# A change to a kernel

A Trainium2 kernel in raw Bass. Each change is traced through the code before it is run; then its result is given, and at the end why.

## The inputs

From the reference program:

~~~python
D_MODEL = 1024
BATCH = 1
SEQ = 512
DEPTH = 1
DEC_BATCH = 8
DEC_SEQ = 8
PAST_LEN = 4096
PAGE_SIZE = 128
PLE_DIM = 256
MIX_WIDTH = D_MODEL
MLSTM_WIDTH = MIX_WIDTH // 2
MLSTM_HEADS = 4
MLSTM_DH = MLSTM_WIDTH // MLSTM_HEADS
MLSTM_CHUNK = 64
POOL_WIDTH = MIX_WIDTH - MLSTM_WIDTH
POOL_WINDOWS = (2, 4, 8, 16)
POOL_GROUPS = len(POOL_WINDOWS)
POOL_GDIM = POOL_WIDTH // POOL_GROUPS
POOL_BUF = max(POOL_WINDOWS) - 1
IN_COLS = 4 * MLSTM_WIDTH + 2 * MLSTM_HEADS + POOL_WIDTH
N_EXPERTS = 64
TOP_K = 8
N_EXPERT_GROUPS = 8
TOPK_GROUPS = 4
EXPERT_FF = 256
SHARED_FF = 256
ROUTED_SCALE = 2.5
MOE_BLOCK = 1024
NORM_EPS = 1e-6
kernel_name = "hymba_mlstm_pool_moe_ple_step"
~~~

The reference program's inputs, by name, type and shape:

~~~text
x_prompt: float32 [1, 512, 1024]
x_sample: float32 [8, 8, 1024]
p_prompt: float32 [1, 1, 512, 256]
p_sample: float32 [1, 8, 8, 256]
state_C: float32 [1, 8, 4, 128, 128]
state_n: float32 [1, 8, 4, 128]
state_m: float32 [1, 8, 4]
state_pool: float32 [1, 8, 15, 512]
norm_mix_g: float32 [1, 1024]
w_in: float32 [1, 1024, 2568]
b_igate: float32 [1, 4]
b_fgate: float32 [1, 4]
head_norm_g: float32 [1, 512]
w_pool: float32 [1, 4, 128, 128]
pool_scale: float32 [1, 512]
w_out: float32 [1, 1024, 1024]
norm_ffn_g: float32 [1, 1024]
router_w: float32 [1, 1024, 64]
router_bias: float32 [1, 64]
ex_w1: float32 [1, 64, 1024, 256]
ex_w3: float32 [1, 64, 1024, 256]
ex_w2: float32 [1, 64, 256, 1024]
sh_w1: float32 [1, 1024, 256]
sh_w3: float32 [1, 1024, 256]
sh_w2: float32 [1, 256, 1024]
norm_ple_g: float32 [1, 1024]
w_ple_gate: float32 [1, 1024, 1024]
w_ple_proj: float32 [1, 256, 1024]
final_norm_g: float32 [1024]
~~~

## The kernel

This version passes the check below. Parts that the changes do not touch are left out, as marked.

~~~python
from contextlib import ExitStack
import concourse.bass as bass
from concourse import mybir
F32 = mybir.dt.float32
I32 = mybir.dt.int32
BF16 = mybir.dt.bfloat16
ALU = mybir.AluOpType
ACT = mybir.ActivationFunctionType
AX = mybir.AxisListType
P = 128
EPS = 1e-6
NEG = -1e30
# ... lines 13 to 77 left out
    return [NT - 1] + list(range(NT - 1))
def expert_steps(kinds):
    steps, p = [], 0
    for kind in kinds:
        if kind == "S":
            steps.append(("S", (p,), 0))
            p += 1
        elif kind == "Q":
            steps.append(("Q", (p, p + 1), 0))
            p += 2
        else:
            steps += [("P", (p, p + 1), 0), ("P", (p + 2, p + 1), 1), ("P", (p + 3, p + 1), 2)]
            p += 4
    return steps
def decoder_step(nc, x_prompt, x_sample, p_prompt, p_sample, state_C, state_n, state_m, state_pool,
                 norm_mix_g, w_in, b_igate, b_fgate, head_norm_g, w_pool, pool_scale, w_out,
                 norm_ffn_g, router_w, router_bias, ex_w1, ex_w3, ex_w2, sh_w1, sh_w3, sh_w2,
                 norm_ple_g, w_ple_gate, w_ple_proj, final_norm_g,
                 y_prompt, y_sample, C_prompt, n_prompt, m_prompt, pool_prompt,
                 C_sample, n_sample, m_sample, pool_sample):
    _, SEQ, DM = x_prompt.shape
    NB, DS, _ = x_sample.shape
    H = state_C.shape[2]
    NE = ex_w1.shape[1]
    FF = ex_w1.shape[3]
    PLE = p_prompt.shape[3]
    R = state_pool.shape[2]
    NP_ = SEQ // P
    NT = NP_ + 1
    NS = NB * DS
    T = SEQ + NS
    TH = T // 2
    TAIL = tail_order(NT)
    KT = DM // P
    MW = H * P
    DE = P + 1
    ROWS = [P] * NP_ + [NS]
    SEGP = R + SEQ
    SEGS = R + DS
    EXT = SEGP + NB * SEGS
    NG = 8
    K = 8
# ... lines 120 to 132 stand in the diff
        for p in places:
            ENDS[p] = n
    REFILL = {n: [] for n in range(HS)}
    holds = {HOMES[p]: p for p in range(5)}
    for p in range(5, HP + 5):
        was = holds[HOMES[p % HP]]
        REFILL[ENDS[was]].append(p)
        holds[HOMES[p % HP]] = p if p < HP else p - HP
    assert sorted(ENDS) == list(range(HP)) and sum(map(len, REFILL.values())) == HP
    LANES = {"S": 4, "P": 3, "Q": 2}
    SHARED_ORDER = [0, 1, NP_, 2, 3]
    NY = 2 * NP_ + 1
    SECOND = {10: (0, 1, 2), 21: (3,), 22: (4, 5), 33: (6, 7, 8)}
    assert [n for j in sorted(SECOND) for n in SECOND[j]] == list(range(NY))
    TE = NE + 7
    assert (SEQ, NS, DM, H, NE, FF, PLE, R) == (512, 64, 1024, 4, 64, 256, 256, 15)
    STORES = 1 + 1 + NB + 2 + 1 + NB + 2
    BLK = [0]
    for j in range(NP_):
        BLK.append(BLK[-1] + SEQ - P * j)
    ctx = ExitStack()
    with ctx:
        def sb(name, shape, dt=F32):
            return ctx.enter_context(nc.sbuf_tensor(name, shape, dt))
        def sem(name):
            return ctx.enter_context(nc.semaphore(name))
        def tok(i):
            return slice(P * i, P * i + ROWS[i])
        xs_dram = nc.dram_tensor("xs_dram", [T, DM], F32).ap()
        m_dram = nc.dram_tensor("m_dram", [H, SEQ], F32).ap()
        xs_quarter = xs_dram.rearrange("t (q n) -> (t q) n", q=4)
        y_dram = nc.dram_tensor("y_dram", [K * T + 2, DM], F32).ap()
        x = sb("x", [P, NT, DM])
        xT = sb("xT", [P, KT, T])
        mixpj = sb("mixpj", [P, NT * DM])
        mixT = mixpj[:, 0:KT * T].rearrange("p (c t) -> p c t", t=T)
        proj = mixpj[:, :].rearrange("p (i n) -> p i n", n=DM)
        ring = sb("ring", [P, 2, KT * 512])
        g_a = sb("g_a", [P, DM])
        wide = sb("wide", [P, 2 * DM])
        junk, g_b = wide[:, 0:DM], wide[:, DM:2 * DM]
        m_bc = [g_b[:, SEQ * b:SEQ * b + SEQ] for b in range(2)]
        ident = sb("ident", [P, P])
        tri = sb("tri", [P, P])
        before = sb("before", [P, P], BF16)
# ... lines 178 to 212 left out
        def ex(n):
            return carve("experts", n)[0]
# ... lines 215 to 276 left out
        rcnt = mx(H * 16).rearrange("p (g n) -> p g n", n=16)
        rcnt_i = mx(H * 16).bitcast(I32).rearrange("p (g n) -> p g n", n=16)
        kw = over(d_at, 2 * MW).rearrange("p (b j d) -> p b j d", j=NP_, d=P)
        kws = over(c_at, 2 * P).rearrange("p (h d) -> p h d", d=P)
        wp_raw, wp_at = carve("mixer", H * P)
        wp = wp_raw.rearrange("p (g d) -> p g d", d=P)
        Ds = over(wp_at, H * NS).rearrange("p (h t) -> p h t", t=NS)[0:NS]
        PTs = over(wp_at + H * NS, H * NS).rearrange("p (h t) -> p h t", t=NS)[0:NS]
        Cp = over(q_at + 2 * MW, H * DE).rearrange("p (h e) -> p h e", e=DE)
        n0nat = over(c_at + MW + H * NS, P)[0:NB * H, :]
        nout = over(c_at + MW + H * NS + P, 2 * P)[0:NB * H, :]
        pp_raw, pp_at = carve("mixer", 2 * MW)
        ppo = pp_raw[0:R, 0:MW]
        pso = pp_raw[0:NS, MW:2 * MW]
        low = [pp_raw[:, TH * m:TH * m + TH] for m in range(2)]
        fac = mx(6 * NT * H).rearrange("p (k i h) -> p k i h", i=NT, h=H)
        ha = over(q_at, 2 * MW).rearrange("p (b n) -> p b n", n=MW)
        WORDS = 2 * KT * FF
        homes = [ex(WORDS + 2 * DM) for _ in range(2)]
        xT_flat = xT[:, :, :].rearrange("p c t -> p (c t)")
        w13 = [ring[:, 0, :]] + [t[:, 0:WORDS] for t in homes] + [xT_flat[:, 0:WORDS], mixpj[:, 0:WORDS]]
        w13 = [t.rearrange("p (w c f) -> p w c f", w=2, f=FF) for t in w13]
        w2s = [ring[:, 1, 0:2 * DM], ring[:, 1, 2 * DM:4 * DM]] + [t[:, WORDS:] for t in homes] + [wide[:, :]]
        w2s = [t.rearrange("p (c n) -> p c n", n=DM) for t in w2s]
        NC = 5 * NT
        xgT_raw, xgT_at = carve("experts", 2 * DM)
        xgT = [xgT_raw[:, DM * k:DM * k + DM].rearrange("p (c t) -> p c t", t=P) for k in range(2)]
        np_w = ex(NE)[0:1, :]
        ex(2 * K * DM - TE * NC - used["experts"])
        table = ex(TE * NC).rearrange("p (e c) -> p e c", c=NC)
        tmod = table[:, :, 0:NT]
        tquo = table[:, :, NT:2 * NT]
        tpick = table[:, :, 2 * NT:NC].bitcast(BF16).rearrange("p e (i c) -> p e i c", c=6)
        xg = [ex(DM) for _ in range(2)]
        lower = ex(NG * NG).rearrange("p (a b) -> p a b", b=NG)
        top = ex(NT * K).rearrange("p (i k) -> p i k", k=K)
        ids, key_col, rank_col = (ex(1)[0:NE, :] for _ in range(3))
        revs = ex(NE)[0:NE, :]
        sh_at = anat_at - 2 * KT * FF
        assert used["experts"] <= sh_at and sh_at >= nb_at + H * DE
        og = [arena[:, sh_at + DM * k:sh_at + DM * k + DM] for k in range(2)]
        sw13 = arena[:, sh_at:anat_at].rearrange("p (w c f) -> p w c f", w=2, f=FF)
        ex(anat_at - used["experts"])
# ... lines 320 to 326 stand in the diff
        valq = [ex(NT * 4 * 6 // 2).bitcast(BF16).rearrange("p (i a c) -> p i a c", a=4, c=6) for _ in range(2)]
        picked = ex(4 * 6).rearrange("p (a c) -> p a c", c=6)
        colsx = ex(NC)
# ... lines 330 to 339 stand in the diff
        selb = ex(NT * NE // 2).bitcast(BF16).rearrange("p (i e) -> p i e", e=NE)
        sc_, bi_, t1_ = (g_a[:, NT * NE * k:NT * NE * (k + 1)].rearrange("p (i e) -> p i e", e=NE) for k in range(3))
        place_i, quo_i, mod_i = (t.bitcast(I32) for t in (sc_, bi_, t1_))
        rbias = g_a[:, 3 * NT * NE:3 * NT * NE + NE]
        sw2 = arena[:, sh_at + 2 * DM:sh_at + 4 * DM].rearrange("p (c n) -> p c n", n=DM)
        ptile = [xg[1][:, PLE * i:PLE * i + PLE] for i in range(NP_)] + [xgT_raw[:, 0:PLE]]
        sel_at = DM // 2
        t2_, sel_, gt_ = (xgT_raw[:, sel_at + NT * NE * k:sel_at + NT * NE * (k + 1)].rearrange("p (i e) -> p i e", e=NE)
                          for k in range(3))
        gs_ = xgT_raw[:, sel_at + 3 * NT * NE:sel_at + 3 * NT * NE + 8 * NT * NG].rearrange(
            "p (k i g) -> p k i g", i=NT, g=NG)
        assert sel_at + 3 * NT * NE + 8 * NT * NG <= 2 * DM and KT * (T + NE) <= NT * DM
        assert xgT_at + sel_at >= v_at and xgT_at + 2 * DM <= nb_at and NP_ * PLE <= DM and PLE <= sel_at
        hTs = [mixpj[:, WORDS + 2 * P * i:WORDS + 2 * P * (i + 1)] for i in range(3)] + [
            xT_flat[:, WORDS:WORDS + 2 * P], mixpj[:, WORDS + 6 * P:WORDS + 6 * P + 2 * NS]]
        hTs = [t.rearrange("p (c t) -> p c t", c=2) for t in hTs]
        rw = mixpj[:, KT * T:KT * T + KT * NE].rearrange("p (c e) -> p c e", e=NE)
        QS = NB * (NS + DS)
        qws = [xT_flat[:, QS * h:QS * h + QS] for h in range(H)]
        qwd = xT_flat[:, 0:H * QS].rearrange("p (h b s) -> p h b s", h=H, s=NS + DS)[:, :, :, 0:DS]
        w_pj = arena[:, sh_at + 2 * DM:sh_at + 4 * DM].rearrange("p (c h n) -> p c h n", c=2, h=2)
        pTp = g_a[:, 0:2 * SEQ].rearrange("p (c t) -> p c t", t=SEQ)
        pTs = pTs_raw[:, :].rearrange("p (c t) -> p c t", t=NS)
        def pT(i):
            return pTp[:, :, P * i:P * i + P] if i < NP_ else pTs
        place32 = [c[:, 0:NT] for c in cols]
        placeq = [c[:, NT:2 * NT] for c in cols]
        pick6 = [c[:, 2 * NT:NC].bitcast(BF16).rearrange("p (i c) -> p i c", i=NT) for c in cols]
        xs2 = [over(k_at + DM * b, DM) for b in range(2)]
        gsig = xg
        y8 = [arena[:, b * K * DM:(b + 1) * K * DM].rearrange("p (k n) -> p k n", n=DM) for b in range(2)]
        partf = sb("partf", [P, NT])
        tilef = sb("tilef", [P, NT])
        toki = sb("toki", [P, 2 * NT], I32)
        token = [sb(f"token{k}", [P, 4]) for k in range(2)]
        rowf = [sb(f"rowf{k}", [P, 1]) for k in range(2)]
        slot = [sb(f"slot{k}", [P, 4], I32) for k in range(DEPTH)]
        yrow = [sb(f"yrow{k}", [P, 1], I32) for k in range(DEPTH)]
        outrow = [sb(f"outrow{k}", [P, 1], I32) for k in range(2)]
        gate = [sb(f"gate{k}", [P, 1]) for k in range(DEPTH)]
        np_f = sb("np_f", [1, 4])
        np_i = sb("np_i", [1, 2], I32)
        bank = [ctx.enter_context(nc.psum_tensor(f"bank{k}", [P, 512], F32)) for k in range(8)]
# ... lines 383 to 393 left out
        filled = sem("filled")
# ... lines 395 to 422 left out
        (s_cols, s_inq, s_onehot, s_index, s_picked, s_gate, s_h, s_xgT, s_out1, s_silu, s_hT, s_out0,
         s_psel, s_mm1, s_pht, s_mm2) = (sem(n) for n in (
             "s_cols", "s_inq", "s_onehot", "s_index", "s_picked", "s_gate", "s_h", "s_xgT", "s_out1", "s_silu",
             "s_hT", "s_out0", "s_psel", "s_mm1", "s_pht", "s_mm2"))
# ... lines 427 to 442 left out
        def free_bank(pe, *key):
# ... lines 444 to 447 left out
            return bank[seat(g)]
        def full_bank(eng, *key):
            eng.wait_ge(filled, AT[key] + 1)
            return bank[seat(AT[key])]
# ... lines 452 to 477 left out
        def kind(j):
            return HALF[j % HS][0]
        def shares(j):
            return kind(j) != "S"
        def places(j):
            return [HP * (j // HS) + p for p in HALF[j % HS][1]]
        def turn_of(j):
            return HALF[j % HS][2]
        def joins(j):
            return kind(j) == "Q" or (kind(j) == "P" and turn_of(j) == 0)
        def depth(j):
            return j % STEPS % DEPTH
        def home(p):
            return HOMES[p % HP]
        def loads_before(p):
            q = p % HP
            return p // HP * LOADS[home(p)] + HOMES[0:q].count(home(p))
        Y_BANKS = (0, 1, 3)
        SHARED = [0]
        for j in range(2 * STEPS):
            SHARED.append(SHARED[-1] + joins(j))
# ... lines 499 to 502 left out
        def _(sp):
# ... lines 504 to 578 left out
            def load_shared(dst, w):
                for b in range(4):
                    sp.dma_start(dst[32 * b:32 * b + 32].rearrange("k (m a) f -> k m (a f)", a=2),
                                 by_quarters(w[0])[b]).then_inc(s_sh, 16)
            sp.wait_ge(s_stat, 16 * (1 + 1 + NB + 2))
            after(sp, "Ms", 1)
            load_shared(sw13[:, 1], sh_w3)
            def keep_xs(i):
                sp.wait_ge(s_xs, i + 1)
                sp.dma_start(xs_dram[P * i:P * i + ROWS[i], :], xs2[i % 2][0:ROWS[i], :]).then_inc(s_xsd[i % 2], 16)
            wait_drained(sp, "Cp", 3)
            sp.dma_start(C_prompt[0, 0].rearrange("h d e -> d h e"), Cp[:, :, 0:P]).then_inc(s_stat, 16)
            sp.wait_ge(s_ha, NP_)
            load_shared(sw13[:, 0], sh_w1)
            keep_xs(0)
            keep_xs(1)
            keep_xs(2)
            wait_drained(sp, "C", 3, 2)
            for b in range(NB):
                sp.dma_start(C_sample[0, b].rearrange("h d e -> d h e"), C0[:, b, :, 0:P]).then_inc(s_stat, 16)
            keep_xs(3)
            def load13(k, e):
                for w, src in enumerate((ex_w1, ex_w3)):
                    sp.dma_start(w13[k][:, w],
                                 src[0, bass.ds(e, 1)].rearrange("a (p c) f -> p (a c) f", c=KT)).then_inc(s_w13[k], 16)
            def load2(k, e):
                sp.dma_start(w2s[k], ex_w2[0, bass.ds(e, 1)].rearrange("a (p c) n -> p (a c) n", c=2)
                             ).then_inc(s_w2[k], 16)
            def expert(m):
                return sp.value_load(order[0:1, bass.ds(m, 1)], min_val=0, max_val=NE - 1)
            after(sp, "wo", NP_, 0)
            load13(home(0), NE - 1)
            load2(home(0), NE - 1)
            wait_drained(sp, "nout")
            sp.dma_start(n_sample[0].rearrange("b h d -> (b h) d"), nout[:, 0:P]).then_inc(s_stat, 16)
            sp.dma_start(n_prompt[0, 0], nout[0:H, P:2 * P]).then_inc(s_stat, 16)
            keep_xs(4)
            sp.wait_ge(s_ha, NT)
            for i in range(NP_):
                sp.dma_start(ptile[i], p_prompt[0, 0, P * i:P * i + P, :]).then_inc(s_p, 16)
            sp.dma_start(ptile[NP_][0:NS, :], p_sample[0].rearrange("b t n -> (b t) n")).then_inc(s_p, 16)
            sp.wait_ge(s_stat, 16 * STORES)
# ... lines 621 to 627 stand in the diff
                load2(home(p), NE - 1 - p)
            sp.dma_start(sw2, sh_w2[0].rearrange("(c p) n -> p c n", p=P)).then_inc(s_sh2, 16)
            sp.wait_ge(s_order, 2)
            sp.wait_ge(s_np, 1)
            passes = sp.value_load(np_i[0:1, 0:1], min_val=1, max_val=PASSES)
            def half_pass(done, place, stop):
                e = {}
                for n in range(HS + 1):
                    now = [p for p in REFILL[n] if p < stop] if n < HS else []
                    then = [p for p in REFILL[n - 1] if p < stop] if n else []
                    for p in now:
                        e[p] = expert(place(p))
                    if now:
                        sp.wait_ge(s_mm1, done + (n + 1))
                    for p in now:
                        load13(HOMES[p % HP], e[p])
                    if then:
                        sp.wait_ge(s_mm2, done + n)
                    for p in then:
                        load2(HOMES[p % HP], e[p])
            with sp.Fori(0, passes * 2 - 1) as h:
                half_pass(h * HS, lambda p: sp.snap((h * HP + p) % NE), HP + 5)
            more = sp.value_load(np_i[0:1, 1:2], min_val=0, max_val=PASSES - 1)
            half_pass(more * STEPS + HS, lambda p: HP + p, HP)
            sp.wait_ge(s_mm1, more * STEPS + (max(SECOND) + 1))
            for n in range(2):
                sp.dma_start(w_pj[:, :, n], w_ple_proj[0, :, 512 * n:512 * n + 512].rearrange("(c p) n -> p c n", p=P)
                             ).then_inc(s_pj, 16)
            final = {HOMES[p]: ENDS[p] + HS for p in range(HP)}
            sp.wait_ge(s_mm1, more * STEPS + (final[0] + 1))
            load_chunk("gt1")
            sp.wait_ge(s_mm2, more * STEPS + (max(final[0], final[1]) + 1))
            load_chunk("gt0")
            sp.wait_ge(s_mm2, more * STEPS + STEPS)
            sp.dma_start(g_b[:, :], bc(final_norm_g)).then_inc(s_gb, 16)
            for b in range(2):
                sp.wait_ge(s_scatter[b], passes * (STEPS // 2 * 16) + 16)
            yk = y_dram[0:K * T, :].rearrange("(t k) n -> t k n", k=K)
            ysample = y_dram[K * SEQ:K * T, :].rearrange("(p k) n -> p k n", k=4)
            for n in range(2):
                sp.dma_start(y8[0][:, 2 * n:2 * n + 2], ysample[:, 2 * n:2 * n + 2]).then_inc(s_ys[n], 16)
            for a, i in enumerate(TAIL):
# ... lines 670 to 687 left out
        def _(pool):
# ... lines 689 to 857 left out
            for what, ps, _ in HALF:
# ... lines 859 to 864 left out
            RANKS = {"S": FIXED - 1, "P": 4, "Q": NE - HP // 16 * 6}
# ... lines 866 to 868 left out
            for what, ps, n in HALF:
# ... lines 870 to 877 left out
            pool.iota(rank_i[:, 0:FIXED], pattern=[[1, FIXED]], base=0, channel_multiplier=0)
            pool.iota(id_i, pattern=[[0, 1]], base=0, channel_multiplier=1)
            pool.iota(rev_i[:, 0:NE - FIXED], pattern=[[-1, NE - FIXED]], base=NE - 1, channel_multiplier=0)
            link(pool.iota(rev_i[:, NE - FIXED:NE], pattern=[[1, FIXED]], base=1, channel_multiplier=0))
# ... lines 882 to 884 left out
            pool.tensor_scalar(revs[:, NE - FIXED:NE], revs[:, NE - FIXED:NE], float(1 << 16), None, ALU.mult
# ... lines 886 to 895 left out
            split(2, 2, NT, NE - FIXED, NE)
            split(2, 2, NT, 0, NE - FIXED)
# ... lines 898 to 945 left out
        def _(act):
# ... lines 947 to 1099 left out
            act.copy(tquo[:, 0:NE - FIXED, :].rearrange("p e i -> p i e"), quo_i[:, :, 0:NE - FIXED])
            act.copy(tmod[:, 0:NE - FIXED, :].rearrange("p e i -> p i e"), mod_i[:, :, 0:NE - FIXED]
# ... lines 1102 to 1127 left out
            with act.Fori(0, passes, 1) as r:
                def out(base, half, j):
# ... lines 1130 to 1132 left out
                    act.copy(og[b][:, 0:512], bank[5][:, :]).then_inc(s_out0, 1)
                def step(base, half, j, first=False):
                    act.wait_ge(s_mm1, base + (j + 1))
                    act.activation(hs, bank[2][:, 0:FF], ACT.Silu).then_inc(s_silu, 1)
# ... lines 1137 to 1139 left out
                    act.copy(hT, bank[4][:, 0:2 * P].rearrange("p (c t) -> p c t", t=P)).then_inc(s_hT, 1)
# ... lines 1141 to 1203 left out
        def _(dve):
# ... lines 1205 to 1760 left out
            def one_hot_common(n, e, w, lanes):
# ... lines 1762 to 1764 left out
                dve.tensor_tensor(inqx[:, :, 0:w], colsx[:, NT:2 * NT].unsqueeze(2).to_broadcast([P, NT, w]),
                                  lanes.unsqueeze(1).to_broadcast([P, NT, w]), ALU.is_equal).then_inc(s_inqx, 1)
                dve.tensor_tensor(matchx.rearrange("p i q j -> p i (q j)"),
                                  colsx[:, 0:NT].unsqueeze(2).to_broadcast([P, NT, P]),
                                  iotaf[:, :].unsqueeze(1).to_broadcast([P, NT, P]), ALU.is_equal)
                dve.wait_ge(s_inqx, n)
                dve.tensor_tensor(valqx[:, :, 0:w], inqx[:, :, 0:w].unsqueeze(3).to_broadcast([P, NT, w, 6]),
                                  colsx[:, 2 * NT:NC].bitcast(BF16).rearrange("p (i c) -> p i c", i=NT).unsqueeze(2)
                                  .to_broadcast([P, NT, w, 6]), ALU.mult)
            def one_hots(base, mixed, j, own, common):
                if joins(j):
                    w, lanes = (3, iotam[:, :]) if kind(j) == "P" else (2, iotar[:, :])
                    one_hot_common(mixed + SHARED[j + 1], common, w, lanes)
                w, lanes = {"S": (4, iotaq[:, :]), "P": (3, iotam[:, :]), "Q": (2, iotar[:, :])}[kind(j)]
                one_hot(base + (j + 1), j % 2, own, w, lanes).then_inc(s_onehot, 1)
            def index(at, k, b, t, done):
                got = b[:, 6 * t:6 * t + 24].rearrange("p (a c) -> p a c", c=6)
                dve.tensor_reduce(token[k % 2][:, :], got[:, :, 0:2], AX.X, ALU.add).then_inc(s_token, 1)
                dve.tensor_tensor(picked, got, diagq[:, :].unsqueeze(2).to_broadcast([P, 4, 6]), ALU.mult
                                  ).then_inc(s_picked, 1)
                dve.wait_ge(s_token, at)
                dve.tensor_scalar(slot[k][:, :], token[k % 2][:, :], 0.5, quarter[:, 0:1], ALU.mult, ALU.add
                                  ).then_inc(s_index, 1)
                dve.wait_ge(s_picked, at)
                dve.tensor_reduce(rowf[k % 2][:, :], picked[:, :, 0:3], AX.XY, ALU.add).then_inc(s_gate, 1)
                done(dve.tensor_reduce(gate[k][:, :], picked[:, :, 3:6], AX.XY, ALU.add))
                dve.wait_ge(s_gate, at)
                dve.tensor_scalar(yrow[k][:, :], rowf[k % 2][:, :], 8.0 * FAR, None, ALU.add)
            def first_index(j):
                index(j + 1, j, full_bank(dve, "pk", j), turn_of(j), lambda ins: drain("v", ins, "pk", j))
            def turned_rows(at, b):
                dve.wait_ge(s_gather[b], at)
                dve.transpose(xgT[b][:, :, :].rearrange("p c (a t) -> p a c t", t=32),
                              xg[b].rearrange("p (a c t) -> p a c t", c=KT, t=32)).then_inc(s_xgT, 1)
            heads = [NE - 1 - k for k in range(FIXED)]
            def table_of(es):
                link(dve.tensor_single_scalar(quo_i[:, :, es], place_i[:, :, es], 5, ALU.arith_shift_right))
                link(dve.tensor_copy(tquo[:, es, :].rearrange("p e i -> p i e"), quo_i[:, :, es]))
                link(dve.tensor_single_scalar(quo_i[:, :, es], place_i[:, :, es], 31, ALU.bitwise_and))
                link(dve.tensor_copy(tmod[:, es, :].rearrange("p e i -> p i e"), quo_i[:, :, es]))
            fixed, others = slice(NE - FIXED, NE), slice(0, NE - FIXED)
            b = full_bank(dve, "pos")
            pos = b[:, 0:NT * NE].rearrange("p (i e) -> p i e", e=NE)
            link(dve.scalar_tensor_tensor(out=t1_, in0=pos, scalar=1.0, in1=sel_, op0=ALU.add, op1=ALU.mult))
# ... lines 1809 to 1816 stand in the diff
            drain("v", dve.tensor_reduce(np_f[0:1, 0:1], b[0:1, NT * NE:(NT + 1) * NE], AX.X, ALU.max), "pos")
            first_index(0)
            dve.wait_ge(s_keys, 1)
            link(dve.tensor_tensor(hits, keys, ident[0:NE, 0:NE], ALU.mult))
            link(dve.tensor_reduce(key_col, hits, AX.X, ALU.add))
            link(dve.tensor_scalar(hits, keys, key_col, None, ALU.is_gt))
            link(dve.tensor_reduce(rank_col, hits, AX.X, ALU.add))
            dve.tensor_scalar(hits, rank_row, rank_col, None, ALU.is_equal).then_inc(s_order, 1)
            link(dve.tensor_scalar(place_i[:, :, others], t1_[:, :, others], -1.0, None, ALU.add))
            link(dve.tensor_single_scalar(quo_i[:, :, others], place_i[:, :, others], 5, ALU.arith_shift_right))
            dve.tensor_single_scalar(mod_i[:, :, others], place_i[:, :, others], 31, ALU.bitwise_and
                                     ).then_inc(s_quo, 1)
# ... lines 1829 to 1835 stand in the diff
            first_index(1)
            dve.wait_ge(s_table, 1)
            dve.wait_ge(s_split, 3)
            one_hots(0, 0, 2, heads[3], None)
            link(dve.tensor_scalar(np_k[:, :], np_k[:, :], 6, 1023, ALU.arith_shift_right, ALU.bitwise_and))
            link(dve.tensor_copy(np_c[:, :], np_k[:, :]))
            link(dve.tensor_tensor(np_c[:, :], np_c[:, :], np_w[:, :], ALU.mult))
            link(dve.tensor_reduce(np_f[0:1, 3:4], np_c[:, :], AX.X, ALU.max))
            link(dve.tensor_tensor(np_f[0:1, 0:1], np_f[0:1, 0:1], np_f[0:1, 3:4], ALU.max))
            link(dve.tensor_scalar(np_f[0:1, 1:2], np_f[0:1, 0:1], -0.5, 1.0 / P, ALU.add, ALU.mult))
            link(dve.tensor_scalar(np_c[:, 0:PASSES - 1], iotaf[0:1, 1:PASSES], np_f[0:1, 1:2], None, ALU.is_lt))
            link(dve.tensor_reduce(np_f[0:1, 2:3], np_c[:, 0:PASSES - 1], AX.X, ALU.add))
            dve.tensor_copy(np_i[0:1, 1:2], np_f[0:1, 2:3])
            dve.tensor_scalar(np_i[0:1, 0:1], np_f[0:1, 2:3], 1.0, None, ALU.add).then_inc(s_np, 1)
            dve.wait_ge(s_silu_sh, NT)
            after(dve, "shT", 2)
            dve.tensor_tensor(hh, hu, hs, ALU.mult).then_inc(s_hsh, 1)
            turned_rows(64, 0)
            first_index(2)
            one_hots(0, 0, 3, heads[4], None)
            turned_rows(64, 1)
            heads += [expert(AHEAD - 1)]
            for k in range(AHEAD):
# ... lines 1859 to 1865 stand in the diff
            with dve.Fori(0, passes, 1) as r:
                def out(base, half, j):
                    b = (j + 1) % 2
                    dve.wait_ge(s_mm2, base + j)
                    dve.wait_ge(s_scatter[b], half + (j + 1) // 2 * 16)
                    dve.tensor_copy(outrow[b][:, :], yrow[depth(j - 1)][:, :])
                    dve.tensor_copy(og[b][:, 512:DM], bank[6][:, :]).then_inc(s_out1, 1)
                def add_second(ys, n):
                    dve.wait_ge(s_yf, ys + (n + 1))
                    b = bank[Y_BANKS[n % 3]]
                    if n == 0:
                        parts = [(x[0:NS, NP_, 0:512], b[0:NS, :]), (x[0:NS, NP_, 512:DM], b[NS:2 * NS, :])]
                    else:
                        c = 512 * ((n - 1) % 2)
                        parts = [(x[:, (n - 1) // 2, c:c + 512], b[:, :])]
                    for into, y in parts:
                        ins = dve.scalar_tensor_tensor(out=into, in0=y, scalar=in_first[0:y.shape[0], :], in1=into,
                                                       op0=ALU.mult, op1=ALU.add)
                    ins.then_inc(s_yd, 1)
                def step(base, half, rows, mixed, ys, j, first=False):
                    dve.wait_ge(s_silu, base + (j + 1))
                    dve.scalar_tensor_tensor(out=hh, in0=bank[2][:, FF:2 * FF], scalar=gate[depth(j)][:, 0:1],
                                             in1=hs, op0=ALU.mult, op1=ALU.mult).then_inc(s_h, 1)
                    if not first:
                        out(base, half, j)
                    for n in SECOND.get(j, ()):
                        add_second(ys, n)
                    dve.wait_ge(s_psel, base + (j + 1))
                    index(base + (j + 4), depth(j + 3), bank[7], turn_of(j + 3), lambda ins: None)
                    turned_rows(rows + (j // 2 + 2) * 64, j % 2)
                    own, common = (places(j + 4) + [None])[0:2]
                    one_hots(base, mixed, j + 4, expert(own), expert(common) if joins(j + 4) else None)
                for j in range(STEPS):
                    step(r * STEPS, r * (STEPS * 8), r * (STEPS * 32), r * SHARED[STEPS], r * NY, j, j == 0)
                out(r * STEPS, r * (STEPS * 8), STEPS)
                dve.wait_ge(s_onehot, r * STEPS + (STEPS + 4))
                dve.tensor_scalar(iotaq[:, :], iotaq[:, :], 4.0, None, ALU.add).then_inc(s_place, 1)
                dve.tensor_scalar(iotam[:, :], iotam[:, :], 3.0, None, ALU.add).then_inc(s_place, 1)
                dve.tensor_scalar(iotar[:, :], iotar[:, :], 2.0, None, ALU.add).then_inc(s_place, 1)
                dve.wait_ge(s_yd, r * NY + NY)
                dve.memset(in_first, 0.0).then_inc(s_place, 1)
                dve.wait_ge(s_place, r * 4 + 4)
# ... lines 1908 to 1985 left out
        def _(pe):
# ... lines 1987 to 2274 left out
            wo(3, 0)
            turn_x(2)
            sample_states(1)
            wo(3, 1)
            router(2)
            wait_drained(pe, "haT", 4)
            wo(4, 0)
            turn_x(3)
            wait_drained(pe, "C", H - 1, 2)
            b = free_bank(pe, "nout")
            pe.transpose(b[0:NB * H, 0:P], C0[:, :, :, P].rearrange("p b h -> p (b h)"), ident[:, :])
            pe.transpose(b[0:H, P:2 * P], Cp[:, :, P], ident[:, :]).then_inc(filled, 1)
            pe.wait_ge(s_sh, 16 * 8)
            first(0, 0, 3)
            router(3)
            first(0, 3, 5)
            turn_x(4)
            first(0, 5, KT)
            router(4)
            first(1)
            turn_h(0)
            first(NP_)
            def positions():
                pe.wait_ge(s_sel0, 2)
                b = free_bank(pe, "pos")
                for i in range(NT + 1):
                    for k in range(min(i + 1, NT)):
                        ins = pe.matmul(b[:, NE * i:NE * i + NE], before[:, :] if k == i else onesb[:, :],
                                        selb[:, k, :], start=(k == 0), stop=(k == min(i, NT - 1)))
                ins.then_inc(filled, 1)
            def pick(at, b, out, j, common):
                t, w = turn_of(j), LANES[kind(j)]
                pe.wait_ge(s_onehot, at)
                for i in range(NT):
                    ins = pe.matmul(out[:, 6 * t:6 * t + 6 * w], match32[b][:, i].rearrange("p q j -> p (q j)"),
                                    valq[b][:, i, 0:w].rearrange("p a c -> p (a c)"), start=(i == 0),
                                    stop=(i == NT - 1))
                if common:
                    wx = 3 if kind(j) == "P" else 2
                    for i in range(NT):
                        ins = pe.matmul(out[:, 6 * (w + t):6 * (w + wx)], matchx[:, i].rearrange("p q j -> p (q j)"),
                                        valqx[:, i, t:wx].rearrange("p a c -> p (a c)"), start=(i == 0),
                                        stop=(i == NT - 1))
# ... lines 2318 to 2324 stand in the diff
            first_pick(0)
            first(2, 7, KT)
            turn_h(NP_)
            pe.wait_ge(s_order, 1)
            b = free_bank(pe, "ord")
            pe.matmul(b[0:1, 0:NE], ids, hits, start=True, stop=True)
            pe.matmul(b[0:1, NE:2 * NE], key_col, hits, start=True, stop=True).then_inc(filled, 1)
            pe.wait_ge(s_p, 16 * NT)
            for i in range(NT):
                r = ROWS[i]
                b = free_bank(pe, "pT", i)
                for c in range(2):
                    ins = pe.transpose(b[:, P * c:P * c + r], ptile[i][0:r, P * c:P * c + P], ident[0:r, 0:r])
                ins.then_inc(filled, 1)
            first(3, 0, 4)
            first_pick(1)
            first(3, 4, KT)
            turn_h(2)
            first_pick(2)
            turn_h(3)
            pe.wait_ge(s_np, 1)
            passes = pe.value_load(np_i[0:1, 0:1], min_val=1, max_val=PASSES)
            for key, _ in GROUPS[AT["shT", 3] - 7:AT["shT", 3] + 1]:
                wait_drained(pe, *key)
            with pe.Fori(0, passes, 1) as r:
                def lanes(j):
                    n = P * LANES[kind(j)] // 4
                    return (slice(0, n), slice(n, P)) if shares(j) else (slice(0, P),)
                def in_lanes(b, j, lhs, rhs, start, stop):
                    if kind(j) != "P":
                        for t, p in zip(lanes(j), places(j)):
                            ins = pe.matmul(b[t, :], lhs[:, t], rhs(home(p)), start=start, stop=stop)
                        return ins
                    own, common = places(j)
                    for lane in range(4):
                        t = slice(LANE * lane, LANE * lane + LANE)
                        ins = pe.matmul(b[t, :], lhs[:, t], rhs(home(own if lane < 3 else common)), start=start,
                                        stop=stop)
                    return ins
                def mm2(base, r, j):
                    pe.wait_ge(s_hT, base + (j + 1))
                    for p in places(j):
                        pe.wait_ge(s_w2[home(p)], r * (LOADS[home(p)] * 32) + (loads_before(p) * 16 + 16))
                    for half in range(2):
                        n = slice(512 * half, 512 * half + 512)
                        for c in range(2):
                            ins = in_lanes(bank[5 + half], j, hT[:, c], lambda k: w2s[k][:, c, n], c == 0, c == 1)
                    ins.then_inc(s_mm2, 1)
                def second(ys, n):
                    if n >= 3:
                        pe.wait_ge(s_yd, ys + (n - 2))
                    else:
                        pe.wait_ge(s_sh2, 16)
                    b = bank[Y_BANKS[n % 3]]
                    if n == 0:
                        h = hTs[NP_]
                        two_lanes(b, lambda c: h[:, c], lambda c: sw2[:, c, 0:512], lambda c: sw2[:, c, 512:DM], 512, 2
                                  ).then_inc(s_yf, 1)
                        return
                    h, at = hTs[(n - 1) // 2], 512 * ((n - 1) % 2)
                    reduce_over(b[:, :], lambda c: h[:, c], lambda c: sw2[:, c, at:at + 512], 2).then_inc(s_yf, 1)
                def step(base, r, j):
                    b = j % 2
                    for n in SECOND.get(j, ()):
                        second(r * NY, n)
                    for p in places(j):
                        pe.wait_ge(s_w13[home(p)], r * (LOADS[home(p)] * 64) + (loads_before(p) * 32 + 32))
                    pe.wait_ge(s_xgT, base + (j + 1))
                    for c in range(KT):
                        wc = 2 * (c % 4) + c // 4
# ... lines 2395 to 2401 stand in the diff
                    for c in range(2):
                        ins = pe.transpose(bank[4][:, P * c:P * c + P], hh[:, c:FF:2], ident[:, :])
                    ins.then_inc(s_pht, 1)
                for j in range(STEPS):
                    step(r * STEPS, r, j)
                pe.wait_ge(s_out1, r * STEPS + (STEPS - 1))
                mm2(r * STEPS, r, STEPS - 1)
            def pj(i):
                r = ROWS[i]
                w = w_pj
                if i == NP_:
                    b = free_bank(pe, "pj", i, 0)
                    two_lanes(b, lambda c: pT(i)[:, c], lambda c: w[:, c, 0], lambda c: w[:, c, 1], 512, 2
                              ).then_inc(filled, 1)
                    return
                for n in range(2):
                    pj_half(i, n)
            def pj_half(i, n):
                b = free_bank(pe, "pj", i, n)
                leave_loop(seat(AT["pj", i, n]))
                reduce_over(b[:, :], lambda c: pT(i)[:, c], lambda c: w_pj[:, c, n], 2).then_inc(filled, 1)
            def leave_loop(k):
                if k == 5:
                    pe.wait_ge(s_out0, passes * STEPS)
                if k == 6:
                    pe.wait_ge(s_out1, passes * STEPS)
                if k == 7:
                    pe.wait_ge(s_gate, passes * STEPS + 3)
            def ysum():
                y = y8[0]
                b = free_bank(pe, "ysum")
                for n in range(2):
                    pe.wait_ge(s_ys[n], 16)
                    for k in range(2 * n, 2 * n + 2):
                        pe.matmul(b[0:NS, :], pairs[:, :], y[:, k, 0:512], start=(k == 0), stop=(k == 3))
                        ins = pe.matmul(b[NS:P, :], pairs[:, :], y[:, k, 512:DM], start=(k == 0), stop=(k == 3))
                ins.then_inc(filled, 1)
            def gate_part(i, n, c0, c1):
                r = ROWS[i]
                w = chunk(f"gt{n}").rearrange("p (c n) -> p c n", n=512)
                for c in range(c0, c1):
                    ins = pe.matmul(bank[seat(AT["gt", i, n])][0:r, :], xT[:, c, tok(i)], w[:, c, :], start=(c == 0),
# ... lines 2444 to 2490 left out
def kernel(**inputs):
# ... lines 2492 to 2502 left out
    heads, dh = inputs["state_n"].shape[2:]
# ... lines 2504 to 2506 left out
    for b in (batch, nb):
        shapes += [(depth, b, heads, dh, dh), (depth, b, heads, dh), (depth, b, heads), (depth, b, rows, width)]
# ... lines 2509 to 2513 left out
~~~

## The check

Each version is built for the chip and then run in the instruction-level simulator with its race detector on. The run must end, and the outputs must be finite and agree with the reference within bounds. A version can fail by a data race, a semaphore race, a deadlock, NaN or inf, wrong values, a read of memory that it has not written, or a refusal by the build. The simulator fills memory that was never written with NaN and refuses most reads of bytes that still belong to an earlier tile.

## Change 1, to the kernel above

~~~diff
--- before.py
+++ after.py
@@ -120,13 +120,13 @@
     LANE = 32
     PASSES = -(-T // (3 * LANE))
     AHEAD = 6
-    HALF = expert_steps("SPPPQPPPSQQ")
+    HALF = expert_steps("PSPPQPPPSQQ")
     HS = len(HALF)
     HP = NE // 2
     STEPS = 2 * HS
     DEPTH = 6
     FIXED = 5
-    HOMES = [0, 1, 2, 3, 4, 0, 1, 3, 2, 4, 0, 3, 1, 2, 4, 3, 0, 1, 2, 4, 3, 1, 0, 2, 4, 1, 3, 0, 2, 1, 3, 4]
+    HOMES = [0, 1, 2, 4, 3, 0, 2, 4, 1, 3, 0, 4, 1, 2, 3, 4, 0, 1, 2, 3, 4, 1, 0, 2, 3, 1, 4, 0, 2, 1, 4, 3]
     LOADS = [HOMES.count(k) for k in range(5)]
     ENDS = {}
     for n, (_, places, _) in enumerate(HALF):
@@ -320,7 +320,8 @@
         hs = ex(FF)
         hh = ex(FF)
         hu = ex(FF)
-        hT = ex(2 * P).rearrange("p (c t) -> p c t", t=P)
+        hT_raw = ex(2 * P)
+        hT = hT_raw.rearrange("p (c t) -> p c t", t=P)
         cols = [ex(NC) for _ in range(2)]
         match32 = [ex(NT * P // 2).bitcast(BF16).rearrange("p (i q j) -> p i q j", q=4, j=32) for _ in range(2)]
         inq = [ex(NT * 4).rearrange("p (i a) -> p i a", a=4) for _ in range(2)]
@@ -330,10 +331,10 @@
         matchx_raw = ex(NT * P // 2)
         matchx = matchx_raw.bitcast(BF16).rearrange("p (i q j) -> p i q j", q=4, j=32)
         rank_row, keys = (ex(NE)[0:NE, :] for _ in range(2))
-        hits_raw = ex(NE)
-        hits = hits_raw[0:NE, :]
-        inqx = hits_raw[:, 0:NT * 3].rearrange("p (i a) -> p i a", a=3)
-        valqx = hits_raw[:, NT * 3:NT * 3 + NT * 3 * 6 // 2].bitcast(BF16).rearrange("p (i a c) -> p i a c", a=3, c=6)
+        hits = hT_raw[0:NE, 0:NE]
+        common_raw = ex(NE)
+        inqx = common_raw[:, 0:NT * 3].rearrange("p (i a) -> p i a", a=3)
+        valqx = common_raw[:, NT * 3:NT * 3 + NT * 3 * 6 // 2].bitcast(BF16).rearrange("p (i a c) -> p i a c", a=3, c=6)
         np_k, np_c = keys[0:1, :].bitcast(I32), rank_row[0:1, :]
         rank_i, rev_i = (matchx_raw[0:NE, NE * k:NE * k + NE].bitcast(I32) for k in range(2))
         id_i = matchx_raw[0:NE, 2 * NE:2 * NE + 1].bitcast(I32)
@@ -621,7 +622,7 @@
             for b in range(2):
                 sp.wait_ge(s_xsd[b], 16 * (3 - b))
             after(sp, "x2T", NT - 1, 1)
-            for p in (1, 2, 4, 3):
+            for p in range(1, FIXED):
                 if home(p) == 3:
                     after(sp, "sh", NP_ - 1)
                 load13(home(p), NE - 1 - p)
@@ -1809,8 +1810,8 @@
             link(dve.tensor_scalar(place_i[:, :, fixed], t1_[:, :, fixed], -1.0, None, ALU.add))
             table_of(fixed)
             dve.wait_ge(s_split, 2)
-            one_hots(0, 0, 0, heads[0], None)
             dve.wait_ge(s_const, 5)
+            one_hots(0, 0, 0, heads[0], heads[1])
             count = b[0:NE, NT * NE:(NT + 1) * NE]
             dve.scalar_tensor_tensor(out=keys, in0=count, scalar=float(NE), in1=revs, op0=ALU.mult, op1=ALU.add
                                      ).then_inc(s_keys, 1)
@@ -1829,7 +1830,7 @@
             b = full_bank(dve, "ord")
             dve.tensor_scalar(order[0:1, 0:NE], b[0:1, 0:NE], 0.25, None, ALU.add).then_inc(s_order, 1)
             drain("v", dve.tensor_scalar(np_k[:, :], b[0:1, NE:2 * NE], 0.25, None, ALU.add), "ord")
-            one_hots(0, 0, 1, heads[1], heads[2])
+            one_hots(0, 0, 1, heads[2], None)
             wait_drained(dve, "ord")
             dve.wait_ge(s_order, 2)
             heads += [expert(k) for k in range(FIXED, AHEAD - 1)]
@@ -1859,7 +1860,7 @@
                 row = table[:, bass.ds(heads[k], 1), :]
                 dve.tensor_copy(table[:, NE + k:NE + k + 1, 0:NT], row[:, :, 0:NT])
                 dve.tensor_scalar(table[:, NE + k:NE + k + 1, NT:2 * NT], row[:, :, NT:2 * NT],
-                                  (-4.0, -3.0, -3.0, -3.0, -3.0, -3.0)[k], None, ALU.add)
+                                  (-3.0, -3.0, -3.0, -3.0, -4.0, -3.0)[k], None, ALU.add)
                 dve.tensor_copy(table[:, NE + k:NE + k + 1, 2 * NT:NC], row[:, :, 2 * NT:NC])
             dve.wait_ge(s_np, 1)
             passes = dve.value_load(np_i[0:1, 0:1], min_val=1, max_val=PASSES)
@@ -2318,7 +2319,7 @@
                 return ins
             def first_pick(j):
                 b = free_bank(pe, "pk", j)
-                pick(j + 1, j % 2, b, j, j > 0).then_inc(filled, 1)
+                pick(j + 1, j % 2, b, j, True).then_inc(filled, 1)
             positions()
             turn_h(1)
             first(2, 0, 7)
@@ -2395,7 +2396,7 @@
                         ins = in_lanes(bank[2], j, xgT[b][:, c], lambda k: w13[k][:, :, wc, :], c == 0, c == KT - 1)
                     ins.then_inc(s_mm1, 1)
                     pe.wait_ge(s_gate, base + (j + 3))
-                    pick(base + (j + 4), (j + 3) % 2, bank[7], j + 3, joins(j + 3) or j == 0).then_inc(s_psel, 1)
+                    pick(base + (j + 4), (j + 3) % 2, bank[7], j + 3, joins(j + 3)).then_inc(s_psel, 1)
                     if j:
                         mm2(base, r, j - 1)
                     pe.wait_ge(s_h, base + (j + 1))
~~~

### Trace

1. The hunks in order.
 - HALF becomes "PSPPQPPPSQQ" and HOMES is a new list of 32. Between them they drive ENDS, REFILL, LOADS and every step's places.
 - hT gains the name hT_raw, with the same 256 words.
 - hits moves into hT_raw[0:64, 0:64]. inqx and valqx stay on the old 64 words, now common_raw.
 - SP's initial loads run p = 1..4 instead of 1, 2, 4, 3.
 - DVE takes the s_const 5 wait before one_hots(0), which now has common heads[1].
 - one_hots(1) becomes heads[2] with no common.
 - The offsets of table rows NE+k change.
 - first_pick always picks the common part.
 - The loop's pick drops "or j == 0".

2. Steps by hand. The new list gives 0:(0,1) turn 0, 1:(2,1) turn 1, 2:(3,1) turn 2, 3: S(4), 4:(5,6), up to 9:(12,10), 10: Q(13,14). Totals are 7 letters before the final Ss and Qs as before: 3+1+6+1+9+1+2 = 23 steps and 4+1+8+2+12+1+4 = 32 places. HS, HP, STEPS = 46 and the SECOND positions hold.

3. Does REFILL ever overwrite a home in use? ENDS starts 0:0, 1:2, 2:1, 3:2, 4:3, 5:4, 6:6, 7:5, 8:6, 9:7.
 - The initial homes are 0,1,2,4,3. p=5 (home 0) refills after step 0, p=6 (home 2) after 1, p=7 (home 4) and p=8 (home 1) after 2, p=9 (home 3) after 3, p=10 (home 0) after 4.
 - Middle: p=16 (home 0) after 9, p=18 (home 2) and p=19 (home 3) after 10.
 - Last: p=32 (home 0) after 20, 33 and 34 after 21, 35 and 36 (homes 4, 3) after 22.
 Each load comes from the true last user, the list is ascending in p, and its 32 entries satisfy the assert. LOADS are 6,7,6,6,7, summing to 32. PE's thresholds use the same LOADS and loads_before, so they match SP's increments.

4. Initial loads: p = 1,2,3,4 go to homes 1,2,4,3, the same home order as before. The guard `if home(p) == 3: after(sp, "sh", NP_ - 1)` now falls on p=4, still last. Experts are NE-1-p, matching heads[p]. `final[0]` is 20+23 and `final[1]` is 21+23, derived from ENDS; the ring is free by those waits.

5. One-hots before the loop. Step 0 needs own place 0 and common place 1: heads[0], heads[1]. Step 1 needs place 2, and joins(1) is false: heads[2], None. Steps 2 and 3 take heads[3] and heads[4], the unchanged calls. All are fixed experts, whose table rows are built by `table_of(fixed)` and the s_split 2 wait. SHARED[1] = 1, so `dve.wait_ge(s_inqx, n)` has n = 1 on the first common. Step 4 then uses SHARED[5] = 2, the second increment. Per pass the base is r*SHARED[46], and one further join (step 46) is carried over, which equals SHARED[1].

6. Can the earlier common overwrite live bytes? matchx_raw holds rank_i, rev_i and id_i, which Pool converts. The matchx write now happens before keys. The wait `dve.wait_ge(s_const, 5)` has moved before it, and it covers rank_row, revs and, through s_order, ids: the outputs of those conversions. Pool's exact increment lines are left out, but DVE's later read of rank_row comes after this wait.

7. Would inqx and valqx clobber hits? The first common is written before hits, and PE's picks 1 and 2 still read valqx after hits is computed. With one buffer that would fail. Now hits is in hT_raw. Its writer and reader chain is linked on DVE, then s_order, then PE's "ord" matmuls. hT's printed writer is `act.copy(hT, ...)` in the loop, after PE's bank 4 transposes, later in PE's queue; the Trainium skill's tensor-engine page says matmuls start and complete in program order. The reads of hits are therefore over. The mixer's earlier tenant of the hT bytes is in left-out lines; DVE has passed `full_bank(dve, "pos")`, which PE fills after its last mixer work, and the shared experts' hs, hh and hu beside it are already in use.

8. Pick columns. Turn 0 writes own 0:18 and common 18:36; index reads 0:24. Turn 1 writes own 6:24 and common 24:36; it reads 6:30. Turn 2 writes 12:30 and 30:36; it reads 12:36. All three first picks have common True, which suits separate "pk" banks. Inside the loop, j=0 picks step 3, an S: own 0:24, read 0:24, so no common is needed. Step 4 joins and writes 0:36; steps 5 and 6 find 24:36 still in bank 7, since `start` clears bits and not data.

9. Is matchx overwritten too soon when joins follow each other? Steps 21, 22 and 23 (Q, Q, P) are now three in a row. DVE at step j builds j+4 after `dve.wait_ge(s_psel, base + (j + 1))`, which is the pick of j+3. The previous common has been read whatever the spacing. Before the loop, the next common after step 0 is step 4, which waits for the pick of step 3, behind first_pick(2) on PE.

10. Wrap to the next pass. Steps 46..49 use places 64..68: 64,65,66,67 in P steps, 68 in S. Their lanes compare against iotam or iotaq before the +3 or +4, so rows need -3,-3,-3,-3,-4. The tuple gives exactly that; k=5 is unused by these steps. Bank 7 persistence across the pass: step 46 picks common at j=43, steps 47 and 48 follow at j=44 and 45.

11. Rank bookkeeping on Pool is mostly left out: RANKS begins S at 4, P at 4, Q at 52. Ranks counted over all places give S 4..7, P 4..51, Q 52..63, and the first FIXED are then overwritten by `pool.iota(rank_i[:, 0:FIXED]...)`. Places 0..4 held one S and four P before; they still do (PPPP S), so ranks 5..63 stay a permutation. The np_w loop runs over HALF itself.

12. Deadlock: Pool's constants precede gathers, and moving s_const before s_onehot 1 puts PE's first pick, and what stands behind it on PE, behind that wait. DVE waited for the same value before first_index(0) already.

13. Weighing: every counter, home and column closes. The riskiest access is the early write of matchx over rank_i and rev_i, closed by `dve.wait_ge(s_const, 5)`; the second is hits in hT, closed by PE order. The unseen Pool increments and the old tenant of hT leave some doubt. The forecast is a pass.

Verdict before the run: it passes the check (chance of passing: 85 in 100).

### Result

The version passed the check. It also gave the right result on a Trainium2 chip.

## Why change 1 passed

A near version produced NaN or inf:

~~~text
NonfiniteError: y_dram has 3072 nan elements, 1.171875%
~~~

From that version to this one:

~~~diff
--- before.py
+++ after.py
@@ -321,5 +321,6 @@
         hh = ex(FF)
         hu = ex(FF)
-        hT = ex(2 * P).rearrange("p (c t) -> p c t", t=P)
+        hT_raw = ex(2 * P)
+        hT = hT_raw.rearrange("p (c t) -> p c t", t=P)
         cols = [ex(NC) for _ in range(2)]
         match32 = [ex(NT * P // 2).bitcast(BF16).rearrange("p (i q j) -> p i q j", q=4, j=32) for _ in range(2)]
@@ -331,8 +332,8 @@
         matchx = matchx_raw.bitcast(BF16).rearrange("p (i q j) -> p i q j", q=4, j=32)
         rank_row, keys = (ex(NE)[0:NE, :] for _ in range(2))
-        hits_raw = ex(NE)
-        hits = hits_raw[0:NE, :]
-        inqx = hits_raw[:, 0:NT * 3].rearrange("p (i a) -> p i a", a=3)
-        valqx = hits_raw[:, NT * 3:NT * 3 + NT * 3 * 6 // 2].bitcast(BF16).rearrange("p (i a c) -> p i a c", a=3, c=6)
+        hits = hT_raw[0:NE, 0:NE]
+        common_raw = ex(NE)
+        inqx = common_raw[:, 0:NT * 3].rearrange("p (i a) -> p i a", a=3)
+        valqx = common_raw[:, NT * 3:NT * 3 + NT * 3 * 6 // 2].bitcast(BF16).rearrange("p (i a c) -> p i a c", a=3, c=6)
         np_k, np_c = keys[0:1, :].bitcast(I32), rank_row[0:1, :]
         rank_i, rev_i = (matchx_raw[0:NE, NE * k:NE * k + NE].bitcast(I32) for k in range(2))
@@ -1810,6 +1811,6 @@
             table_of(fixed)
             dve.wait_ge(s_split, 2)
+            dve.wait_ge(s_const, 5)
             one_hots(0, 0, 0, heads[0], heads[1])
-            dve.wait_ge(s_const, 5)
             count = b[0:NE, NT * NE:(NT + 1) * NE]
             dve.scalar_tensor_tensor(out=keys, in0=count, scalar=float(NE), in1=revs, op0=ALU.mult, op1=ALU.add
~~~

The easiest place to break was the memory holding the first common one-hot. It is now built before `hits`, and `first_pick` passes `True`, so PE multiplies by `valqx` for steps 0, 1 and 2. Place 1's share is read at turns 0, 1 and 2.

In the near version `hits`, `inqx` and `valqx` shared `hits_raw`. `first_index(0)` protects pick 0 only. DVE then wrote `hits` across partitions 0 to 63, all 64 words, including words 15 to 59 that hold `valqx`. Picks 1 and 2 multiplied by what was left, so some tokens of place 1 were likely lost and their `y_dram` rows never written. The message fits: 3072 is three rows of 1024, and 1.171875% of 262144 elements is the size of one `ysample` load, 128 × 2 × 1024. Memory never written holds NaN by the stated check.

`hits = hT_raw[0:NE, 0:NE]` and `common_raw` keep the bytes apart. In the starting kernel the first common was built after `full_bank(dve, "ord")`, when `hits` was dead.

The moved `dve.wait_ge(s_const, 5)` did not decide it: `matchx` shares bytes with `rank_i`, `rev_i` and `id_i`, but `dve.wait_ge(s_split, 2)`, before `one_hots(0)` in both versions, already comes after Pool's reads of them. The clobber of `valqx` follows from DVE's program order alone. The rule, one live value per byte, comes from the code.

The trace in hindsight. The forecast was right. Step 7 decided it, naming the single-buffer failure: "With one buffer that would fail"; step 6 closed the `matchx` overlap.

One count is false. Step 2: "Totals are 7 letters before the final Ss and Qs". Before the final `SQQ` stand 8 letters, `PSPPQPPP`; the sums 23 and 32 are right.

Steps 6, 7 and 11 rested partly on left-out lines: Pool's increments of `s_const`, the earlier tenant of the `hT` bytes, and the loop over `HALF` that fills the ranks. The pass settles them for the checked run, and the separate chip run gave the right result. No run shows the near version with only one of its two differences mended.

To carry over. When a buffer's first write moves earlier, list every later reader up to its last one, and check that no other name for the same bytes is written in between, here `hits` over `valqx`.
